# A change to a kernel

A Trainium2 kernel in raw Bass. Each change is traced through the code before it is run; then its result is given, and at the end why.

## The inputs

From the reference program:

~~~python
D_MODEL = 1024
BATCH = 1
SEQ = 256
DEPTH = 2
HEAD_DIM = 64
N_MIX_HEADS = D_MODEL // HEAD_DIM
CONV_WIDTH = D_MODEL // 4
CONV_GROUPS = CONV_WIDTH // HEAD_DIM
RET_HEADS = (N_MIX_HEADS - CONV_GROUPS) // 2
MOBA_HEADS = N_MIX_HEADS - CONV_GROUPS - RET_HEADS
RET_WIDTH = RET_HEADS * HEAD_DIM
MOBA_WIDTH = MOBA_HEADS * HEAD_DIM
IN_COLS = 4 * RET_WIDTH + 3 * MOBA_WIDTH + 3 * CONV_WIDTH
CONV_K = 3
RET_CHUNK = 128
MOBA_BLOCK = 256
MOBA_TOPK = 3
MOBA_Q_CHUNK = 16
REL_BUCKETS = 32
REL_MAX_DIST = 128
ROPE_BASE = 10000.0
D_FF = 256 * ((8 * D_MODEL // 3 + 255) // 256)
DN_ALPHA = (2.0 * DEPTH) ** 0.25
DN_BETA = (8.0 * DEPTH) ** -0.25
LN_EPS = 1e-5
F32 = jnp.float32
CTX_LEN = 256
GRID_W = 64
N_Q_HEADS = 8
N_KV_HEADS = 2
GQA_GROUP = N_Q_HEADS // N_KV_HEADS
Q_WIDTH = N_Q_HEADS * HEAD_DIM
KV_WIDTH = N_KV_HEADS * HEAD_DIM
CONV_WIDTH_2 = D_MODEL - Q_WIDTH
CONV_KERNEL = 31
IN_COLS_2 = Q_WIDTH + 2 * KV_WIDTH + 2 * CONV_WIDTH_2
Q_BLOCK = 128
def setup_inputs(seed=0):
    out = dict(first_inputs(seed))
    for name, value in second_inputs(seed + 1).items():
        if name != "x":
            out[name + "_2"] = value
    return out
def setup_inputs(seed=0):
    import zlib
    import numpy as np
    out = dict(_drawn_inputs(seed))
    spreads = {}
    factors = {'rel_bias': 3.522,
     'q_gain_2': 8.0,
     'k_gain_2': 8.0,
     'conv_b_2': 3.861,
     'ln_g_2': 4.602,
     'ln_b_2': 5.14,
     'beta_attn_2': 5.265,
     'beta_conv_2': 5.383,
     'final_g_2': 2.825}
    for name, (base, spread) in spreads.items():
        noise = np.random.default_rng([zlib.crc32(name.encode()), seed]).standard_normal(out[name].shape)
        drawn = base * np.exp(spread * noise) if base else spread * noise
        out[name] = __import__('jax').numpy.asarray(drawn.astype(out[name].dtype))
    for name, factor in factors.items():
        out[name] = (out[name] * factor).astype(out[name].dtype)
    return out
~~~

## The kernel

This version passes the check below. Parts that the changes do not touch are left out, as marked.

~~~python
from collections import namedtuple
from contextlib import ExitStack
import concourse.bass as bass
import numpy as np
from concourse import mybir
F32 = mybir.dt.float32
I32 = mybir.dt.int32
U32 = mybir.dt.uint32
ALU = mybir.AluOpType
ACT = mybir.ActivationFunctionType
AX = mybir.AxisListType.X
P = 128
D = 1024
S = 256
TT = S // P
DK = D // P
L = 2
HD = 64
RET_H, MOBA_H = 6, 6
# ... lines 20 to 29 left out
CW2, TAPS2 = 512, 31
# ... lines 31 to 34 left out
EH, EK, TOPK = 8, 128, 16
PICKS = EH * TOPK
# ... lines 37 to 39 left out
RING = 8
BESIDE = RING + TT
# ... lines 42 to 56 left out
ROW_AT, TURNS_TAKEN, LAST_USE = ring_plan(256)
NSCALE = 4
TAP_HEADS = 12
# ... lines 60 to 65 stand in the diff
WS = 4
WCOL = 4096
MODS_N, MODP, MODW = 6, 4, D // 4
# ... lines 69 to 77 left out
PER_LAYER = ("inputs_loaded rows_loaded late_rows_loaded stored groups_done dve_step silu_ready gates_loaded stat_ready "
             "root_ready norm_ready xT_ready cols_ready proj_ready conv_in_ready rot_ready qkT_ready max_ready probs_ready "
             "probsT_ready ret_ready conv_ready conv_read pad_ready diag_ready act_in_ready act_out_ready merged_ready "
             "catT_ready mix_read y_scale_ready y_read h_ready picksT_ready keysT_ready score_read up_read conv_done "
             "gelu_done hidden_ready picks_ready rows_used gelu_ready coef_ready weights_spread scaled_rows_used scale_ready "
             "h_copied sums_added down_read").split()
# ... lines 84 to 91 left out
    def of(self, *name):
        return self.at[name]
class Banks:
    def __init__(self, pe, banks):
        self.pe, self.banks, self.i, self.read_out = pe, banks, 0, {}
    def take(self, sem, value):
        b = self.banks[self.i % len(self.banks)]
        self.i += 1
        self.hold(b, sem, value)
# ... lines 101 to 105 left out
        self.banks, self.i = [x for x in self.in_turn() if x != b], 0
    def put_back(self, b):
        self.banks, self.i = [b] + self.in_turn(), 0
    def hold(self, b, sem, value):
        if b in self.read_out:
            self.pe.wait_ge(*self.read_out[b])
        self.read_out[b] = (sem, value)
# ... lines 113 to 126 left out
def program(nc, A, out):
    with ExitStack() as ctx:
        named = {}
        def sem(name):
            return ctx.enter_context(nc.semaphore(name))
# ... lines 132 to 135 left out
        mod_stored = [sem(f"mod_stored{i}") for i in range(2)]
        row_landed = [sem(f"row_landed{i}") for i in range(BESIDE)]
        pair_landed = [sem(f"pair_landed{i}") for i in range(PLACES)]
        first_loaded = [sem(f"first_loaded{i}") for i in range(WS)]
# ... lines 140 to 146 stand in the diff
        mod_loaded = [sem(f"mod_loaded{i}") for i in range(3)]
        mod_bias_loaded = sem("mod_bias_loaded")
        keys_loaded = sem("keys_loaded")
        up_loaded = [sem(f"up_loaded{i}") for i in range(UPS)]
        down_loaded = [sem(f"down_loaded{i}") for i in range(2)]
        left_used = sem("left_used")
        beside_used = sem("beside_used")
        ctx_loaded = sem("ctx_loaded")
        tables_loaded = sem("tables_loaded")
        final_loaded = sem("final_loaded")
        final_ready = sem("final_ready")
        out_stored = sem("out_stored")
        def layer_signals(which):
            return Signals(weights_loaded=[sem(f"weights_loaded{i}_{which}") for i in range(WS)],
                           **{name: sem(f"{name}_{which}") for name in PER_LAYER})
        layers = [layer_signals(l) for l in range(L)]
        first_and_last = [(one.weights_loaded[0].num, one[-1].num) for one in layers]
        def clear_layer(pool, l):
            pool.sem_clear(range(first_and_last[l][0], first_and_last[l][1] + 1))
            pool.sem_inc(cleared, 1)
        mod_dram = nc.dram_tensor("mod_dram", (L, 2, 6 * D), F32, kind="Internal").ap()
        rel_dram = nc.dram_tensor("rel_dram", (MOBA_H, 2 * S - 1), F32, kind="Internal")
        bias_dram = nc.dram_tensor("bias_dram", (P, MOBA_H * 3 * P), F32, kind="Internal").ap()
# ... lines 170 to 178 left out
        X = sbuf("X", [P, TT, D])
        W = sbuf("W", [P, WS, WCOL])
        XT = sbuf("XT", [P, DK, S])
        CT = sbuf("CT", [P, DK, S])
        ROWS = sbuf("ROWS", [P, RING, D])
        H = sbuf("H", [P, TT, D])
# ... lines 185 to 187 left out
        WGT = sbuf("WGT", [P, TT, PICKS])
        DOT = sbuf("DOT", [P, TT, PICKS])
# ... lines 190 to 196 stand in the diff
        COEF = sbuf("COEF", [P, TT, PICKS])
        BASE = sbuf("BASE", [P, 1])
# ... lines 199 to 203 left out
        PS = ctx.enter_context(nc.psum_tensor("PS", [P, 8, 512], F32))
        x_dram = A["x"].rearrange("o (t p) d -> p (o t) d", p=P)
# ... lines 206 to 209 left out
        def wview(name, l, o, n):
            return A[name][:, D * o:D * (o + n)].rearrange("l (p k n) -> l p k n", p=P, k=DK)[l]
# ... lines 212 to 220 left out
        def transposes(pe, s, banks, groups, name, src, n_k, sem_, base, width=P):
# ... lines 222 to 241 left out
        def first_load(sp, c, layer):
            if layer < L:
                name, n = "w_in", 512
                sp.dma_start(wslot(c, DK, n), wview(name, layer, c * 512, n)).then_inc(first_loaded[c], 16)
            else:
                name, o, n = CHUNKS2[c]
                sp.dma_start(wslot(c, DK, n), wview(name, layer - L, o, n)).then_inc(first_loaded[c], 16)
# ... lines 249 to 253 left out
        def small_rows(sp, l):
# ... lines 255 to 259 left out
            for i, name in enumerate(("ln_g_2", "ln_b_2")):
                sp.dma_start(LNR[:, i, :], A[name].rearrange("(o l) n -> l o n", o=1)[l].to_broadcast([P, CW2])).then_inc(gains_loaded, 16)
        def raw_load(sp, l):
            sp.dma_start(RAW[0:3 * FT, :], A["ffn_conv_w"].rearrange("l k (f p) -> l (k f) p", p=P)[l]).then_inc(raw_loaded, 16)
            sp.dma_start(RAW[3 * FT:3 * FT + 6, :], A["conv_w"].rearrange("l k (f p) -> l (k f) p", p=P)[l]).then_inc(raw_loaded, 16)
# ... lines 265 to 286 left out
        def left_in(engine, i):
            slot = left_slot(i)
            beside = (L * 2 * PICKS - LEFT - 1 - slot) // BESIDE + 1
            engine.wait_ge(row_landed[slot], 16 * (beside + (1 if i < RING else 2 + (i - RING) // (RING - 2))))
# ... lines 291 to 325 left out
        def mod_pe(pe, s, banks, groups, g):
# ... lines 327 to 338 left out
            ins.then_inc(s.groups_done, groups.mark("mod", g))
            groups.at["mod", g, "bank"] = b
        def mod_act(act, s, groups, g):
            act.wait_ge(s.groups_done, groups.of("mod", g))
            if g >= 2:
                act.wait_ge(mod_stored[g % 2], 32 * (g // 2))
            nc.scalar.copy(mod_rows_of(g), PS[:, groups.at["mod", g, "bank"], 0:MODW]).then_inc(mod_read, 1)
            act.wait_ge(mod_read, g + 1)
# ... lines 347 to 358 left out
        def stream_buffers(ph, latent):
# ... lines 360 to 379 left out
            AR = ROWS[:].rearrange("p k d -> p (k d)")
# ... lines 381 to 428 left out
        def stream_pe_in(pe, s, banks, groups, B, beside=None, first=0, turned=0):
            for i, (c, t) in enumerate(PROJ2_ORDER):
# ... lines 431 to 438 left out
                matmul_rows(pe, b, (0, n), lambda k: XT[:, k, t * P:(t + 1) * P],
                            lambda k: wslot(c, DK, n)[:, k, :], DK).then_inc(s.groups_done, groups.mark("proj", c, t))
                groups.at["proj", c, t, "bank"] = b
            for j in range(8):
# ... lines 443 to 446 left out
                matmul_rows(pe, b, (0, S), lambda k: wslot(c, DK, 512)[:, k, (j % 4) * P:(j % 4 + 1) * P],
                            lambda k: XT[:, k, :], DK).then_inc(s.groups_done, groups.mark("u", j))
# ... lines 449 to 454 left out
        def context_mixer_pe(pe, s, banks, groups, B, beside):
# ... lines 456 to 507 left out
            for t in range(TT):
                for c in range(2):
# ... lines 510 to 512 left out
                    matmul_rows(pe, b, (0, 512), lambda k: CT[:, 4 + k, t * P:(t + 1) * P],
                                lambda k: wslot(c, DK, 512)[:, 4 + k, :], 4).then_inc(s.groups_done, groups.mark("y", c, t))
# ... lines 515 to 526 left out
            for t in range(TT):
                for c in range(2):
                    b = banks.take(s.mix_read, t * 2 + c + 1)
                    matmul_rows(pe, b, (0, 512), lambda k: CT[:, k, t * P:(t + 1) * P],
                                lambda k: wslot(c, DK, 512)[:, k, :], 4).then_inc(s.groups_done, groups.mark("mix", c, t))
# ... lines 532 to 540 left out
        def peer_pe(pe, s, banks, groups, B, heads, first=0):
# ... lines 542 to 581 left out
        def latent_mixer_pe(pe, s, banks, groups, B, first):
# ... lines 583 to 631 left out
            def product(name, t, c, sem, value):
# ... lines 633 to 636 left out
                b = banks.take(sem, value)
                matmul_rows(pe, b, (0, 512), lambda k: CT[:, k0 + k, t * P:(t + 1) * P],
                            lambda k: wslot(c, DK, 512)[:, k0 + k, :], 4).then_inc(s.groups_done, groups.mark("product", name, t, c))
# ... lines 640 to 708 left out
        def stream_sp(sp, s, groups, B, l, who, beside=None, first=0, left=False, before=None):
# ... lines 710 to 864 left out
        def latent_mixer_act(act, s, groups, B, left):
# ... lines 866 to 875 left out
            def probs_turned(j):
# ... lines 877 to 879 left out
                nc.scalar.copy(B["PT"][:, j % 2, 0:nk], PS[:, b, 0:nk]).then_inc(s.probsT_ready, 1)
# ... lines 881 to 911 left out
            if left:
                act.wait_ge(s.stored, 16)
            for c in range(2):
                b = bank("product", "O", 0, c)
                nc.scalar.activation(H[:, 0, c * 512:(c + 1) * 512], PS[:, b, :], ACT.Copy, scale=ri[:, 0, 0:1]).then_inc(s.y_read, 1)
# ... lines 917 to 928 left out
            for c in range(2):
                b = bank("product", "Y", 1, c)
                nc.scalar.copy(H[:, 1, c * 512:(c + 1) * 512], PS[:, b, :]).then_inc(s.y_read, 1)
# ... lines 932 to 936 left out
            def second_h():
                act.wait_ge(s.score_read, 2 * heads_up_to(HEADS2, TT - 1, EH))
# ... lines 939 to 950 left out
        def copy_h(s, t):
            nc.scalar.copy(h_of(t), H[:, t, :]).then_inc(s.h_copied, 1)
        def softmax_act(act, s, B, t, h0, h1, searched):
            act.wait_ge(s.act_in_ready, searched)
            e = B["EI"][:, 2 + t, h0 * TOPK:h1 * TOPK]
            nc.scalar.activation(e, e, ACT.Exp).then_inc(s.act_out_ready, 1)
# ... lines 957 to 959 left out
        def stream_pool(pool, s, groups, B, left=False):
            if left:
                for i in range(LEFT):
                    if i >= RING:
                        pool.wait_ge(left_used, i - RING + 3)
# ... lines 965 to 1088 left out
        def context_mixer_dve(dve, s, link, norms, groups, B, SRC):
# ... lines 1090 to 1092 left out
            def conv_norm(step):
# ... lines 1094 to 1104 left out
                else:
                    dve.wait_ge(s.conv_read, TT)
                    link(nc.vector.tensor_tensor(B["Y"], B["Y"], LNR[:, 0:1, :].to_broadcast([P, TT, CW2]), ALU.mult))
                    nc.vector.tensor_tensor(B["Y"], B["Y"], LNR[:, 1:2, :].to_broadcast([P, TT, CW2]), ALU.add).then_inc(s.act_in_ready, 1)
# ... lines 1109 to 1134 left out
            for t in range(TT):
                dve.wait_ge(s.y_read, 2 * t + 2)
                for c in range(2):
                    dve.wait_ge(s.groups_done, groups.of("mix", c, t))
                    cols = slice(c * 512, (c + 1) * 512)
                    nc.vector.scalar_tensor_tensor(H[:, t, cols], PS[:, groups.at["mix", c, t, "bank"], :], o_scale[:, t:t + 1],
                                                   H[:, t, cols], ALU.mult, ALU.add).then_inc(s.mix_read, 1)
                dve.wait_ge(s.mix_read, 2 * t + 2)
                link(nc.vector.tensor_tensor(H[:, t, :], H[:, t, :], B["ROW"][0], ALU.mult))
                nc.vector.tensor_tensor(SRC[:, t, :], SRC[:, t, :], H[:, t, :], ALU.add).then_inc(s.merged_ready, 1)
# ... lines 1145 to 1147 left out
                nc.vector.tensor_tensor(H[:, t, :], H[:, t, :], B["ROW"][1], ALU.add).then_inc(s.h_ready, 1)
        def latent_mixer_dve(dve, s, link, norms, groups, B, SRC):
# ... lines 1150 to 1176 left out
            def add_product(name, t, c, scale):
# ... lines 1178 to 1180 left out
                nc.vector.scalar_tensor_tensor(H[:, t, cols], PS[:, groups.at["product", name, t, c, "bank"], :], scale,
                                               H[:, t, cols], ALU.mult, ALU.add).then_inc(s.mix_read, 1)
            def onto_x(t):
                nc.vector.tensor_tensor(SRC[:, t, :], SRC[:, t, :], H[:, t, :], ALU.add).then_inc(s.merged_ready, 1)
# ... lines 1185 to 1188 left out
            def shifted_h(t):
                nc.vector.tensor_tensor(H[:, t, :], H[:, t, :], B["ROW"][1], ALU.add).then_inc(s.h_ready, 1)
# ... lines 1191 to 1239 left out
        def search_for(dve, s, link, B, heads, latent, silus):
# ... lines 1241 to 1253 left out
            def search_keys(t, h0, h1):
                dve.wait_ge(s.score_read, 2 * heads_up_to(heads, t, h1))
# ... lines 1256 to 1355 left out
        with ExitStack() as ph:
            BC = stream_buffers(ph, False)
            CX = sbuf("CX", [P, TT, D], at=ph)
            of_context = Groups()
            AR = ROWS[:].rearrange("p k d -> p (k d)")
            ACCF, HF = (x[:].rearrange("p t d -> p (t d)") for x in (ACC, H))
            CTF, CXF = CT[:].rearrange("p k s -> p (k s)"), CX[:].rearrange("p t d -> p (t d)")
            PIECES = {FRONT: [AR[:, 0:2 * D], AR[:, 2 * D:4 * D], AR[:, 4 * D:6 * D], BC["QKT"][:]],
                      SECOND: [AR[:, 6 * D:8 * D], HF, KV[:], ACCF], TAIL: [CTF, BC["QKT"][:], ACCF, CXF]}
            VF, EIF = (BC[name][:].rearrange("p t n -> p (t n)") for name in ("V", "EI"))
            SCR = BC["BV"][:].rearrange("p h k -> p (h k)")[0:16, :]
            SCS = BC["TF"][:].rearrange("p g k -> p (g k)")[0:16, 0:P]
            REL = BC["TV"][:].rearrange("p g k -> p (g k)")[0:REL_BUCKETS + 1, 0:MOBA_H]
            BUCK = EIF[0:REL_BUCKETS + 1, 0:2 * S - 1]
            RELT = VF[0:MOBA_H, 0:2 * S - 1]
            NB = 3 * P
            HANK = [AR[:, 6 * D + h * NB:6 * D + (h + 1) * NB] for h in range(5)] + [BC["PROJ2"][:, D:D + NB]]
            of_setup = Groups()
            BIAS_BEHIND = 8
            def setup_pe(pe, banks):
# ... lines 1376 to 1384 left out
                nc.tensor.matmul(PS[0:MOBA_H, b, 0:2 * S - 1], REL, BUCK, start=True, stop=True).then_inc(s.groups_done, groups.mark("rel"))
# ... lines 1386 to 1389 left out
            def bias_pe(pe, banks):
                s, groups = layers[0], of_setup
                pe.wait_ge(s.late_rows_loaded, 12 * 16)
                for h in range(MOBA_H):
# ... lines 1394 to 1399 stand in the diff
                        src = bass.AP(rel_dram, h * (2 * S - 1) + first, [[1, P], [1, n]])
                        sp.dma_start(HANK[h][:, o:o + n], src).then_inc(layers[0].late_rows_loaded, 16)
            def bias_act(act):
                s, groups = layers[0], of_setup
                for h in range(MOBA_H):
# ... lines 1405 to 1412 stand in the diff
                sp.dma_start(SCR[8:16, :], A["c_ctx_2"].rearrange("(k p) -> k p", p=P)).then_inc(s.inputs_loaded, 16)
                sp.dma_start(C[:], A["consts"]).then_inc(consts_loaded, 16)
                for g in range(MOD_SETUP):
                    mod_bias(sp, g)
                sp.dma_start(CX[:], ctx_dram).then_inc(ctx_loaded, 16)
                for g in range(MOD_SETUP):
                    mod_load(sp, g)
# ... lines 1420 to 1425 stand in the diff
            def setup_act(act):
                s, groups = layers[0], of_setup
# ... lines 1428 to 1432 left out
                nc.scalar.copy(RELT, PS[0:MOBA_H, groups.at["rel", "bank"], 0:2 * S - 1]).then_inc(s.proj_ready, 1)
                act.wait_ge(s.proj_ready, 1)
                act.dma_start(rel_dram.ap(), RELT).then_inc(s.stored, 16)
# ... lines 1436 to 1439 left out
            def setup_dve(dve):
# ... lines 1441 to 1443 left out
                link(nc.vector.memset(SC, 0.0))
# ... lines 1445 to 1449 left out
                nc.vector.tensor_copy(SC[:, :, 0:2], PS[:, groups.at["sc", "bank"], 0:16].rearrange("p (w k) -> p k w", w=2)).then_inc(s.cols_ready, 1)
            def context_pe_cols(pe, banks):
                s, groups = layers[1], of_context
# ... lines 1453 to 1459 left out
                for g in range(MOD_SETUP):
                    pe.wait_ge(mod_read, g + 1)
# ... lines 1462 to 1466 left out
            def context_dve_cols(dve):
# ... lines 1468 to 1473 left out
                nc.vector.tensor_copy(BC["COLC"][:].rearrange("p j n -> p (j n)"), PS[:, groups.at["cols", "bank"], 0:136]).then_inc(s.cols_ready, 1)
# ... lines 1475 to 1489 left out
            def context_sp(sp):
                s, groups = layers[1], of_context
                setup_sp(sp)
                def beside(late_chunk, gates):
# ... lines 1494 to 1497 left out
                    sp.wait_ge(s.groups_done, groups.of("mod", 2))
                    mod_bias(sp, 3)
                    sp.wait_ge(s.groups_done, groups.of("mod", 3))
# ... lines 1501 to 1503 left out
                    sp.wait_ge(s.groups_done, groups.of("mod", 4))
# ... lines 1505 to 1509 left out
                stream_sp(sp, s, groups, BC, 0, 1, beside, first=1)
# ... lines 1511 to 1515 left out
                sp.dma_start(cx_dram, CXF).then_inc(s.stored, 16)
                sp.wait_ge(s.h_ready, TT)
                mod_load_piece(sp, 6, 2)
                sp.wait_ge(s.stored, 16)
                mod_load_piece(sp, 6, 3)
                sp.wait_ge(s.groups_done, groups.of("mod", 5))
                mod_bias(sp, 6)
                mod_load(sp, 7)
# ... lines 1524 to 1530 stand in the diff
                sp.wait_ge(s.groups_done, groups.of("mod", 6))
                mod_bias(sp, 7)
                mod_load(sp, 9)
                sp.wait_ge(s.groups_done, groups.of("mod", 7))
                mod_bias(sp, 8)
                mod_load(sp, 10)
                sp.wait_ge(s.groups_done, groups.of("mod", 8))
                mod_bias(sp, 9)
                mod_load(sp, 11)
                sp.wait_ge(s.groups_done, groups.of("mod", 9))
                mod_bias(sp, 10)
                sp.wait_ge(s.groups_done, groups.of("mod", 10))
# ... lines 1543 to 1554 stand in the diff
                    mod_act(act, s, groups, MOD_SETUP + i)
                setup_act(act)
                stream_act_in(act, s, groups, BC, S, beside, rooted=TT)
# ... lines 1558 to 1568 stand in the diff
                setup_dve(dve)
                dve.wait_ge(consts_loaded, 16)
                dve.wait_ge(ctx_loaded, 16)
# ... lines 1572 to 1576 left out
                for t in range(TT):
                    stream_dve_norm(dve, s, norms, BC, CX, t)
                context_dve_cols(dve)
                dve.wait_ge(layers[0].stored, 16)
                stream_dve_in(dve, s, link, norms, groups, BC, CX, 0, False, 0, turned=TT)
                context_mixer_dve(dve, s, link, norms, groups, BC, CX)
                search_keys, search_pairs, softmax_tail = search_for(dve, s, link, BC, HEADS, False, 1)
                for t in range(TT):
                    for h0, h1 in HEADS[t]:
                        search_keys(t, h0, h1)
                    search_pairs(t, 0, EH)
                for t in range(TT):
                    softmax_tail(t, 0, EH, t)
            def context_pool(pool):
                s, groups = layers[1], of_context
                pool.wait_ge(consts_loaded, 16)
                stream_pool(pool, s, groups, BC)
        with ExitStack() as ph:
            PROJ = sbuf("PROJ1", [P, TT, QKV1], at=ph)
            DEC = sbuf("DEC", [P, RET_H, 3 * P], at=ph)
            BIAS = G[:].rearrange("p (h n) -> p h n", h=MOBA_H)
# ... lines 1598 to 1602 left out
            SUM = sbuf("SUM1", [P, 2, 2 * MOBA_H], at=ph)
# ... lines 1604 to 1626 left out
            def up_half(i, half):
                s, o = (2 + half, 2) if i % UPS == 0 else (UPS - 1 - i % UPS, 2 * half)
                return W[:, s, o * D:o * D + DK * 2 * P].rearrange("p (k n) -> p k n", k=DK)
            PROJ_CH = [(o, min(512, QKV1 - o)) for o in range(0, QKV1, 512)]
            CONV_CH = [(QKV1, 512), (QKV1 + 512, 256)]
# ... lines 1632 to 1637 stand in the diff
            PROJ_ORDER = [(c, t) for t in range(TT) for c in range(3)] + [(c, t) for c in range(3, NPC) for t in range(TT)]
            TURNS = {0: 0, 2: 1}
            of_first = [Groups() for _ in range(L)]
            def first_pe(pe):
                for l in range(L):
                    s, groups = layers[l], of_first[l]
                    banks = Banks(pe, [0, 1, 2, 3])
                    if l == 0:
# ... lines 1646 to 1652 stand in the diff
                    b = banks.take(s.cols_ready, 1)
                    nc.tensor.transpose(PS[:, b, 0:3 * FT + 6], RAW[:], ident[0:3 * FT + 6, 0:3 * FT + 6]).then_inc(
                        s.groups_done, groups.mark("cols"))
                    for i, (c, t) in enumerate(PROJ_ORDER):
                        n = PROJ_CH[c][1]
                        if i in TURNS:
# ... lines 1659 to 1661 left out
                            for j in range(2):
                                b = banks.take(s.xT_ready, u * 2 + j + 1)
                                for k in range(4):
                                    o = (4 * j + k) * P
                                    ins = nc.tensor.transpose(PS[:, b, k * P:(k + 1) * P], X[:, u, o:o + P], ident)
# ... lines 1667 to 1673 left out
                        matmul_rows(pe, b, (0, n), lambda k: XT[:, k, t * P:(t + 1) * P],
                                    lambda k: wslot(c % WS, DK, n)[:, k, :], DK).then_inc(
                            s.groups_done, groups.mark("proj", c, t))
                        groups.at["proj", c, t, "bank"] = b
                    for j in range(6):
# ... lines 1679 to 1683 left out
                        matmul_rows(pe, b, (0, S), lambda k: wslot(c % WS, DK, n)[:, k, (j % 4) * P:(j % 4 + 1) * P],
                                    lambda k: XT[:, k, :], DK).then_inc(s.groups_done, groups.mark("u", j))
# ... lines 1686 to 1743 left out
                    for t in range(TT):
                        for c in range(2):
# ... lines 1746 to 1748 left out
                            matmul_rows(pe, b, (0, 512), lambda k: CT[:, k, t * P:(t + 1) * P],
                                        lambda k: wslot(c, DK, 512)[:, k, :], DK).then_inc(
                                s.groups_done, groups.mark("mix", c, t))
                            groups.at["mix", c, t, "bank"] = b
                    for t in range(TT):
# ... lines 1754 to 1761 left out
                        if t == 1:
                            pe.wait_ge(beside_used, 2 * PICKS * l + EARLY + TURNED + (RET_H + MOBA_H) * PER_HEAD + LATE)
# ... lines 1764 to 1795 left out
            def first_sp(sp):
                for l in range(L):
                    s, groups = layers[l], of_first[l]
                    if l == 0:
                        sp.wait_ge(cleared, 1)
                        sp.wait_ge(layers[1].act_out_ready, 1 + TT)
                        sp.wait_ge(layers[1].weights_spread, TT)
                    else:
                        sp.wait_ge(cleared, 2)
                        sp.wait_ge(layers[0].stored, 16)
                    def load(c):
                        name, o, n = ("w_in", *IN_CH[c]) if c < 8 else ("w_out", (c - 8) * 512, 512)
                        sp.dma_start(wslot(c % WS, DK, n), wview(name, l, o, n)).then_inc(s.weights_loaded[c % WS], 16)
# ... lines 1809 to 1814 stand in the diff
                        load(c)
                        if c == 4 and l + 1 < L:
                            raw_load(sp, l + 1)
                    up_v = A["w_up"].rearrange("l (f h p k n) -> l f h p k n", h=2, p=P, k=DK, n=2 * P)[l]
# ... lines 1819 to 1829 left out
                    sp.wait_ge(s.groups_done, groups.of("ms", MOBA_H - 1))
# ... lines 1831 to 1833 left out
                    if l == L - 1:
                        sp.wait_ge(s.act_in_ready, MOBA_H)
# ... lines 1836 to 1856 left out
                    if l == 0:
                        sp.wait_ge(beside_used, 2 * PICKS)
                        sp.dma_start(cs_dram[l], PROD[:]).then_inc(s.stored, 16)
            def first_act(act):
# ... lines 1861 to 1863 left out
                def x_turned(l, t):
                    for j in range(2):
                        b = bank(l, "xT", t, j)
                        nc.scalar.copy(XT[:, 4 * j:4 * j + 4, t * P:(t + 1) * P], PS[:, b, :].rearrange("p (k s) -> p k s", k=4)
                                       ).then_inc(layers[l].xT_ready, 1)
# ... lines 1869 to 1881 stand in the diff
                            x_turned(l, TURNS[i])
                        o, n = PROJ_CH[c]
                        b = bank(l, "proj", c, t)
                        nc.scalar.copy(PROJ[:, t, o:o + n], PS[:, b, 0:n]).then_inc(s.proj_ready, 1)
                        if l and i == 0:
                            h_in_psum(l)
                    for j in range(6):
                        b = bank(l, "u", j)
                        nc.scalar.copy(CONV[:, j, :], PS[:, b, 0:S]).then_inc(s.conv_in_ready, 1)
# ... lines 1891 to 1893 left out
                    for j in range(3):
                        b = bank(l, "mqk", j)
                        nc.scalar.copy(MT(2 * j), PS[:, b, 0:S])
                        nc.scalar.copy(MT(2 * j + 1), PS[:, b, S:2 * S]).then_inc(s.qkT_ready, 1)
                    for j in range(3):
                        b = bank(l, "rqk", j)
                        nc.scalar.copy(RT[:, 2 * j:2 * j + 2, :].rearrange("p k s -> p (k s)"), PS[:, b, :]).then_inc(s.qkT_ready, 1)
                    root(act, s, TT * RET_H, 0, 1.0 / HD, 0)
                    for i in range(MOBA_H):
# ... lines 1903 to 1905 left out
                        nc.scalar.activation(PR[:, i % 2, P:3 * P], PR[:, i % 2, P:3 * P], ACT.Exp, bias=NM[:, 2 * i + 1:2 * i + 2],
                                             accum_out=SUM[:, 0, MOBA_H + i:MOBA_H + i + 1]).then_inc(s.probs_ready, 1)
                    for name, k0 in (("yT", 0), ("oT", 3)):
                        for j in range(2):
                            b = bank(l, name, j)
                            n = 2 - j
                            nc.scalar.copy(CT[:, k0 + 2 * j:k0 + 2 * j + n, :].rearrange("p k s -> p (k s)"), PS[:, b, 0:n * S]).then_inc(s.catT_ready, 1)
                    for t in range(TT):
                        root(act, s, 1, 1 + t, 1.0, 0)
                    for t in range(TT):
                        for j in range(2):
                            b = bank(l, "x1T", t, j)
                            nc.scalar.copy(XT[:, 4 * j:4 * j + 4, t * P:(t + 1) * P], PS[:, b, :].rearrange("p (k s) -> p k s", k=4)
                                           ).then_inc(s.xT_ready, 1)
                    def hidden(i, r):
                        act.wait_ge(s.groups_done, of_first[l].of("up", i, 0))
                        act.wait_ge(s.conv_done, max(i, 1))
                        nc.scalar.copy(APAD[:, r, :, 2:2 + S], PS[:, 2 * r, :].rearrange("p (j s) -> p j s", j=2)).then_inc(s.up_read, 1)
                        act.wait_ge(s.conv_done, i + 2)
                        nc.scalar.activation(HC[:, r], HC[:, r], ACT.Gelu).then_inc(s.gelu_done, 1)
                    for i in range(PAIRS):
                        if i == len(DOTS) - 1:
                            act.wait_ge(beside_used, 2 * PICKS * l + PICKS)
                            nc.scalar.activation(DOT[:, 0, :], DOT[:, 0, :], ACT.Gelu).then_inc(s.gelu_ready, 1)
                        hidden(i, i % 2)
                    for t in range(TT):
                        root(act, s, 1, 3 + t, 1.0, 0)
                        if t == 0 and l + 1 < L:
                            act.wait_ge(cleared, 2)
# ... lines 1935 to 1937 left out
            def first_dve(dve):
                def columns(l):
                    dve.wait_ge(layers[l].groups_done, of_first[l].of("cols"))
                    nc.vector.tensor_copy(COLS[:], PS[:, 0, 0:3 * FT + 6]).then_inc(layers[l].cols_ready, 1)
                for l in range(L):
                    s, groups = layers[l], of_first[l]
                    link = dve_chain(dve, s)
# ... lines 1945 to 1951 stand in the diff
                            beside_in(dve, l, m)
                            nc.vector.tensor_tensor_reduce(beside_slot(l, m), beside_slot(l, m), h, 1.0, 0.0, ALU.mult, ALU.add,
                                                           DOT[:, 0, m:m + 1]).then_inc(beside_used, 1)
                        taken["dots"] += n
                    def sums(n):
                        for m in range(taken["sums"], taken["sums"] + n):
                            slot, coef, total = beside_slot(l, PICKS + m), COEF[:, 0, m:m + 1], H[:, 0, :] if l else PROD[:]
# ... lines 1959 to 1962 left out
                                dve.wait_ge(beside_used, 2 * PICKS * l + PICKS + m)
                                nc.vector.scalar_tensor_tensor(total, slot, coef, total, ALU.mult, ALU.add).then_inc(beside_used, 1)
# ... lines 1965 to 1971 stand in the diff
                    qr = QROT.rearrange("p t (h d) -> p t h d", h=12)
                    for half, (f1, f2, op) in enumerate(((cos, sin, ALU.subtract), (sin, cos, ALU.add))):
# ... lines 1974 to 1979 left out
                    dots(TURNED, in_psum)
# ... lines 1981 to 2041 left out
                    dve.wait_ge(s.groups_done, groups.of("pv", MOBA_H - 1))
# ... lines 2043 to 2046 left out
                    def norm(t, halves, i, rows):
# ... lines 2048 to 2059 left out
                        nc.vector.tensor_tensor(X[:, t, :], X[:, t, :], PROJ[:, 1, rows:rows + D], ALU.add).then_inc(s.h_ready, 1)
# ... lines 2061 to 2105 left out
                    for t in range(TT):
                        if t:
                            sums(PICKS - (LEFT if l else 0) - taken["sums"])
# ... lines 2109 to 2112 left out
                        if t == 0 and l + 1 < L:
                            dve.wait_ge(cleared, 2)
                            columns(l + 1)
                        if l + 1 == L:
                            latent_dve_head(dve, t)
            def first_pool(pool):
                for l in range(L):
                    fetches = 2 * PICKS - (LEFT if l else 0)
# ... lines 2121 to 2132 stand in the diff
                                pool.wait_ge(layers[0].stored, 16)
                            clear_layer(pool, 1 - l)
                        if l * 2 * PICKS + n >= BESIDE:
# ... lines 2136 to 2140 left out
        AR = ROWS[:].rearrange("p k d -> p (k d)")
        KX = AR[:, 0:2 * D].rearrange("p (t d) -> p t d", t=TT)
        KS = AR[:, 2 * D:4 * D].rearrange("p (t d) -> p t d", t=TT)
        KGATE = AR[:, 4 * D:5 * D]
        KVS = AR[:, 5 * D:5 * D + TT * 2 * KVW].rearrange("p (t n) -> p t n", t=TT)
        KD = AR[:, 6 * D:6 * D + TT * 2 * KVW].rearrange("p (t h c d) -> p t h c d", t=TT, h=KVH, c=2)
# ... lines 2147 to 2152 left out
        def keys_pe_rows(pe, s, banks, groups):
            pe.wait_ge(s.norm_ready, 2 * TT)
            transposes(pe, s, banks, groups, "kxT", lambda t, k: KS[:, t, k * P:(k + 1) * P], DK, s.xT_ready, 8)
        def keys_pe_proj(pe, s, banks, groups):
            pe.wait_ge(s.xT_ready, 12)
            for t in range(TT):
                b = banks.take(s.proj_ready, 4 + t + 1)
                matmul_rows(pe, b, (0, 2 * KVW), lambda k: XT[:, k, t * P:(t + 1) * P], lambda k: KW[:, k, :], DK).then_inc(
# ... lines 2161 to 2165 left out
        def keys_sp(sp, s, B):
            sp.wait_ge(s.picks_ready, TT * EH)
            sp.wait_ge(s.stored, 16)
# ... lines 2169 to 2182 left out
        def keys_act_proj(act, s, groups):
            for t in range(TT):
                act.wait_ge(s.groups_done, groups.of("kproj", t))
                nc.scalar.copy(KVS[:, t, :], PS[:, groups.at["kproj", t, "bank"], 0:2 * KVW]).then_inc(s.proj_ready, 1)
        def keys_act_turn(act, s, groups, B):
            act.wait_ge(s.groups_done, groups.of("kT", 0))
            nc.scalar.copy(B["KTC"][:, 1], PS[:, groups.at["kT", 0, "bank"], :].rearrange("p (k s) -> p k s", k=KVH)).then_inc(s.qkT_ready, 1)
# ... lines 2190 to 2230 left out
        with ExitStack() as ph:
# ... lines 2232 to 2235 left out
            def latent_pe(pe):
                for l in range(L):
                    s, groups = layers[l], of_layer[l]
                    if l == 0:
                        pe.wait_ge(cleared, 3)
# ... lines 2241 to 2251 left out
                    for n in range(TT * PICKS):
# ... lines 2253 to 2268 left out
                        if l + 1 < L and n == NEXT_COLS:
                            ahead = Banks(pe, [2, 3, 4, 5])
                            ahead.read_out = dict(banks.read_out)
                            pe.wait_ge(cleared, 4)
# ... lines 2273 to 2283 left out
            def latent_sp(sp):
                for l in range(L):
# ... lines 2286 to 2291 left out
                    sp.wait_ge(cleared, 3 + l)
# ... lines 2293 to 2305 left out
                for t in range(TT):
                    sp.wait_ge(final_ready, t + 1)
                    sp.dma_start(out_dram[:, t, :], X[:, t, :]).then_inc(out_stored, 16)
                sp.wait_ge(out_stored, 16 * TT)
            def latent_act_head(act):
                act.wait_ge(cleared, 3)
                stream_act_head(act, layers[0], of_layer[0], B, 0)
            def latent_act(act):
                for l in range(L):
# ... lines 2315 to 2321 left out
                    for n in range(TT * PICKS):
# ... lines 2323 to 2337 left out
                        if l + 1 < L and n == NEXT_ROOT:
                            act.wait_ge(cleared, 4)
# ... lines 2340 to 2346 left out
                        nc.scalar.activation(DOT[:, t, one], DOT[:, t, one], ACT.Gelu).then_inc(s.gelu_ready, 1)
                        act.wait_ge(s.weights_spread, group_of(n) + 1)
                        act.wait_ge(s.gelu_ready, n + 1)
                        nc.scalar.activation(COEF[:, t, one], DOT[:, t, one], ACT.Copy, scale=WGT[:, t, one]).then_inc(s.coef_ready, 1)
# ... lines 2351 to 2356 left out
            def latent_dve_head(dve, t):
                if t == 0:
                    dve.wait_ge(cleared, 3)
# ... lines 2360 to 2368 left out
            def latent_dve(dve):
                def final(t):
# ... lines 2371 to 2373 left out
                    nc.vector.scalar_tensor_tensor(X[:, t, :], X[:, t, :], r[:, 0:1], FG[:], ALU.mult, ALU.mult).then_inc(final_ready, 1)
                for l in range(L):
# ... lines 2376 to 2383 left out
                    def onto_stream(t):
# ... lines 2385 to 2388 left out
                        nc.vector.tensor_tensor(X[:, t, :], X[:, t, :], ACC[:, t, :], ALU.add).then_inc(s.sums_added, 1)
# ... lines 2390 to 2393 left out
                    for n in range(TT * PICKS):
                        t, m = divmod(n, PICKS)
                        if m == 0:
                            dve.wait_ge(s.h_copied, t + 1)
# ... lines 2398 to 2414 left out
                        if l + 1 < L and n == NEXT_STAT:
                            dve.wait_ge(cleared, 4)
# ... lines 2417 to 2515 left out
def chunked(given):
    w = {n: by_chunk(given[n], [512] * (given[n].shape[-1] // 512)) for n in ("w_out", "w_o_2", "peer_wq_2")}
    mod = given["w_mod_2"].reshape(L, DK, P, MODS_N, MODP, MODW)
# ... lines 2519 to 2547 left out
~~~

## The check

Each version is built for the chip and then run in the instruction-level simulator with its race detector on. The run must end, and the outputs must be finite and agree with the reference within bounds. A version can fail by a data race, a semaphore race, a deadlock, NaN or inf, wrong values, a read of memory that it has not written, or a refusal by the build. The simulator fills memory that was never written with NaN and refuses most reads of bytes that still belong to an earlier tile.

## Change 1, to the kernel above

~~~diff
--- before.py
+++ after.py
@@ -60,6 +60,7 @@
 def taps_at(i):
     return range(TAPS2 * i // TAP_HEADS, TAPS2 * (i + 1) // TAP_HEADS)
 LEFT = 26
+SC_AT = 2 * HD + P + 3 * CW2
 LEFT_FIRST, LEFT_SECOND = 5, 8
 FOUND = [(0, 0, 1), (0, 1, 2)] + [(t, 2 * q, 2 * q + 2) for t in range(TT) for q in range(4) if t + q]
 UPS = 3
@@ -140,7 +141,7 @@
         raw_loaded = sem("raw_loaded")
         small_loaded = sem("small_loaded")
         gains_loaded = sem("gains_loaded")
-        x_loaded = sem("x_loaded")
+        bias_stored = sem("bias_stored")
         cleared = sem("cleared")
         consts_loaded = sem("consts_loaded")
         mod_read = sem("mod_read")
@@ -190,7 +191,7 @@
         ONE = sbuf("ONE", [1, 32])
         G = sbuf("G", [P, MOBA_H * 3 * P])
         RAW = sbuf("RAW", [3 * FT + 6, P])
-        SC = DOT[:].rearrange("p t n -> p (t n)").rearrange("p (k m) -> p k m", k=DK)
+        SC = G[:, SC_AT:SC_AT + DK * 32].rearrange("p (k m) -> p k m", k=DK)
         XF = X[:].rearrange("p t d -> p (t d)")
         MODB = XF[0:1, 0:D]
         MODS = XF[:, D:D + 2 * MODW].rearrange("p (i n) -> p i n", i=2)
@@ -1394,6 +1395,8 @@
                     b = banks.take(s.score_read, h + 1)
                     nc.tensor.matmul(PS[:, b, 0:NB], flip, HANK[h], start=True, stop=True).then_inc(s.groups_done, groups.mark("bias", h))
                     groups.at["bias", h, "bank"] = b
+                pe.wait_ge(s.score_read, MOBA_H)
+                banks.read_out.clear()
             def bias_sp(sp):
                 for h in range(MOBA_H):
                     for first, n, o in ((P, P, 0), (0, 2 * P, P)):
@@ -1405,8 +1408,8 @@
                     act.wait_ge(s.groups_done, groups.of("bias", h))
                     nc.scalar.copy(HANK[h], PS[:, groups.at["bias", h, "bank"], 0:NB]).then_inc(s.score_read, 1)
                 act.wait_ge(s.score_read, MOBA_H)
-                act.dma_start(bias_dram[:, 0:5 * NB], AR[:, 6 * D:6 * D + 5 * NB]).then_inc(s.stored, 16)
-                act.dma_start(bias_dram[:, 5 * NB:6 * NB], HANK[5]).then_inc(s.stored, 16)
+                act.dma_start(bias_dram[:, 0:5 * NB], AR[:, 6 * D:6 * D + 5 * NB]).then_inc(bias_stored, 16)
+                act.dma_start(bias_dram[:, 5 * NB:6 * NB], HANK[5]).then_inc(bias_stored, 16)
             def setup_sp(sp):
                 s = layers[0]
                 sp.dma_start(SCR[0:8, :], A["c_2"].rearrange("o (k p) -> (o k) p", p=P)).then_inc(s.inputs_loaded, 16)
@@ -1420,6 +1423,7 @@
                 small_rows(sp, 0)
                 for c in range(WS):
                     first_load(sp, c, L)
+                raw_load(sp, 0)
                 sp.wait_ge(s.groups_done, of_setup.of("mod", MOD_SETUP - 1))
                 mod_bias(sp, MOD_SETUP)
                 mod_load(sp, MOD_SETUP)
@@ -1524,7 +1528,7 @@
                 sp.wait_ge(s.groups_done, groups.of("pq", TT - 1, 1))
                 mod_load(sp, 8)
                 mod_stored_to(sp, 5)
-                sp.dma_start(X[:], x_dram).then_inc(x_loaded, 16)
+                sp.dma_start(X[:], x_dram).then_inc(ctx_loaded, 16)
                 sp.wait_ge(s.groups_done, groups.of("ps", TT - 1, 1, 1))
                 sp.wait_ge(layers[0].stored, 16)
                 bias_sp(sp)
@@ -1543,12 +1547,12 @@
                 mod_bias(sp, 11)
                 for c in (0, 1):
                     first_load(sp, c, 0)
-                sp.wait_ge(layers[0].stored, 3 * 16)
-                raw_load(sp, 0)
                 sp.wait_ge(s.groups_done, groups.of("mod", 11))
                 for c in (2, 3):
                     first_load(sp, c, 0)
                 mod_stored_to(sp, 11)
+            def first_h_in_psum(act, l):
+                nc.scalar.copy(PS[:, 6:8, :].rearrange("p n d -> p (n d)"), H[:, l, :]).then_inc(layers[l].h_copied, 1)
             def context_act(act):
                 s, groups = layers[1], of_context
                 def beside(i):
@@ -1558,11 +1562,15 @@
                 act.wait_ge(consts_loaded, 16)
                 context_mixer_act(act, s, groups, BC, beside)
                 for g in range(MOD_BESIDE, L * MODS_N):
+                    if g == L * MODS_N - 2:
+                        for t in range(TT):
+                            softmax_act(act, s, BC, t, 0, EH, 1 + t + 1)
+                    if g == L * MODS_N - 1:
+                        act.wait_ge(cleared, 1)
+                        first_h_in_psum(act, 0)
                     mod_act(act, s, groups, g)
                     if g == BIAS_BEHIND:
                         bias_act(act)
-                for t in range(TT):
-                    softmax_act(act, s, BC, t, 0, EH, 1 + t + 1)
                 mod_stored_to(act, L * MODS_N - 1)
             def context_dve(dve):
                 s, groups = layers[1], of_context
@@ -1632,6 +1640,7 @@
             IN_CH = PROJ_CH + CONV_CH
             NPC = len(PROJ_CH)
             EARLY, TURNED, PER_HEAD, LATE = 42, 6, 2, 24
+            BEFORE_COLUMNS = 6
             DOTS = [8, 12, 12]
             SUMS = [[15] * 8, [13] * 3 + [12] * 5]
             BEHIND = 2
@@ -1646,7 +1655,7 @@
                         pe.wait_ge(cleared, 1)
                         pe.wait_ge(layers[1].act_out_ready, 1 + TT)
                         pe.wait_ge(layers[1].weights_spread, TT)
-                        pe.wait_ge(x_loaded, 16)
+                        pe.wait_ge(ctx_loaded, 2 * 16)
                     else:
                         pe.wait_ge(cleared, 2)
                     pe.wait_ge(raw_loaded, 16 * 2 * (l + 1))
@@ -1809,6 +1818,7 @@
                     last = [("proj", c, 1) for c in range(NPC)]
                     if l == 0:
                         sp.dma_start(DEC[:].rearrange("p h n -> p (h n)"), A["decay"]).then_inc(tables_loaded, 16)
+                        sp.wait_ge(bias_stored, 2 * 16)
                         sp.dma_start(G[:], bias_dram).then_inc(tables_loaded, 16)
                     for c in range(4, 10):
                         sp.wait_ge(s.groups_done, groups.of(*last[c - 4]))
@@ -1869,13 +1879,12 @@
                 def h_in_psum(l):
                     if l:
                         act.wait_ge(layers[l - 1].down_read, 2 * TT)
-                    nc.scalar.copy(PS[:, 6:8, :].rearrange("p n d -> p (n d)"), H[:, l, :]).then_inc(layers[l].h_copied, 1)
+                    first_h_in_psum(act, l)
                 for l in range(L):
                     s = layers[l]
                     if l == 0:
                         act.wait_ge(cleared, 1)
                         act.wait_ge(layers[1].weights_spread, TT)
-                        h_in_psum(l)
                         x_turned(l, 0)
                     for i, (c, t) in enumerate(PROJ_ORDER):
                         if i in TURNS and TURNS[i]:
@@ -1945,7 +1954,6 @@
                     if l == 0:
                         dve.wait_ge(cleared, 1)
                         nc.vector.tensor_scalar(ALPHAI[:], ident, ALPHA, None, ALU.mult)
-                        columns(l)
                     taken = {"dots": 0, "sums": 0}
                     def dots(n, h):
                         for m in range(taken["dots"], taken["dots"] + n):
@@ -1965,7 +1973,10 @@
                         taken["sums"] += n
                     in_psum = PS[:, 6:8, :].rearrange("p n d -> p (n d)")
                     dve.wait_ge(s.h_copied, 1)
-                    dots(EARLY, in_psum)
+                    if l == 0:
+                        dots(BEFORE_COLUMNS, in_psum)
+                        columns(l)
+                    dots(EARLY - taken["dots"], in_psum)
                     dve.wait_ge(s.proj_ready, TT * NPC)
                     cos, sin = (angles(c).to_broadcast([P, TT, 12, 32]) for c in (C_COS1, C_SIN1))
                     qk = PROJ[:, :, 0:2 * RW].rearrange("p t (h d) -> p t h d", h=12)
@@ -2121,12 +2132,13 @@
                     for n in range(fetches):
                         if l == 0 and n == 2:
                             pool.wait_ge(raw_loaded, 16 * 2)
-                            pool.wait_ge(layers[1].groups_done, of_context.of("mod", L * MODS_N - 1))
+                            pool.wait_ge(layers[1].groups_done, of_context.of("mod", 9))
+                            pool.wait_ge(mod_read, 10)
                             clear_layer(pool, 0)
                         if l == 0 and n in (0, 2):
                             pool.wait_ge(layers[1].picks_ready, 1 + n // 2)
-                        if l == 0 and n == RING:
-                            pool.wait_ge(layers[1].groups_done, of_context.of("mod", 9))
+                        if l == 0 and n == 6:
+                            pool.wait_ge(bias_stored, 2 * 16)
                         if n == PICKS + 40:
                             pool.wait_ge(layers[l].groups_done, of_first[l].of("mix", 1, TT - 1))
                             if l:
~~~

### Trace

1. The diff, hunk by hunk.
- `SC_AT` = 2*64 + 128 + 3*512 = 1792.
- `x_loaded` goes and `bias_stored` comes.
- `SC` moves from `DOT` to `G`.
- `bias_pe` gains a wait on layer 0 `score_read` and `banks.read_out.clear()`.
- The two bias stores count on `bias_stored`.
- `raw_load(sp, 0)` moves into setup.
- The X load counts on `ctx_loaded`.
- The old wait for `stored` 48 goes.
- `first_h_in_psum` runs on ACT before `mod_act` of group 11, writing banks 6 and 7. Both `softmax_act` calls move before group 10.
- `BEFORE_COLUMNS` = 6. PE waits for `ctx_loaded` 32.
- SP waits for `bias_stored` before loading `G`.
- The first-phase ACT calls the shared helper for later layers only.
- `columns(0)` follows six dots.
- Pool clears layer 0 after mod 9 and `mod_read` 10. At n = 6 it waits for `bias_stored` 32, and the n = 8 wait goes.

2. Is the new `SC` in bounds? `DK * 32` is 256, so it spans columns 1792 to 2047 of the 2304 in `G`. The `memset(SC, 0.0)` and the `tensor_copy` into it go through the name `SC`, as the printed setup shows, so the moved bytes are written before use. The preceding 1792 columns look sized for the small rows; their declarations are left out.

3. Can the load of `G` overtake a mod matmul that reads `SC`? SP waits for `groups.of("mod", 11)` in `context_sp`. Only later, in `first_sp`, does it issue `sp.dma_start(G[:], bias_dram)`. That group's increment sits on the last matmul, and the Trainium skill on TensorE says matmuls complete in program order. This closes. `DOT` is now free for early dots, so a dot result written before mod 11 no longer damages `SC`.

4. `bias_dram` is written by two ACT DMAs, 16 each. The wait is `bias_stored >= 32`, the full sum, with no third producer. The read of `bias_dram` is ordered.

5. Does the clear of layer 0 meet a pending wait or increment? ACT runs `mod_act` 8, then `bias_act`, which waits for `score_read` 6, then `mod_act` 9, which makes `mod_read` 10. Pool waits for that before `clear_layer(pool, 0)`, so the bias copies and ACT's wait lie before it. `late_rows_loaded` 192 was waited for by PE before the bias matmuls. The stores no longer use layer 0 `stored`, so their late completion cannot land on it after the clear.

6. PE's own wait, `pe.wait_ge(s.score_read, MOBA_H)`, must also precede the clear. Pool waits for group mod 9, which PE issues after the bias block if that block follows mod 8 on PE as on ACT. PE's call site is left out. Within that order, all later takes would have named `layers[0].score_read`; `read_out.clear()` removes those stale waits.

7. Does `clear()` also drop a protection that is still needed? The six bias entries are covered by `score_read` 6. Mod 8's bank was read by ACT before `bias_act`. Other entries depend on the bank list. With eight banks in turn, mods 6, 7, 8 and six bias takes are nine takes, which cover every bank if nothing stands between them. The list itself is not printed.

8. The older waits on `layers[0].stored` for 16 sit in `context_sp` before `bias_sp` and in `context_dve` before the mixer. SP's must pass for the HANK loads to happen, hence before mod 9. DVE's must pass before `picks_ready` 1, which Pool awaits at n = 0. Both precede the clear.

9. Deadlock? ACT before group 10 needs `act_in_ready`, from DVE's search, which takes no mod 10 result. Before group 11 ACT needs `cleared` 1. Pool needs mod 9, `mod_read` 10, `raw_loaded` 32 and `picks_ready` 1, none of which needs mod 11. Raw loads are issued in setup with no wait on Pool. The chain ends.

10. Is `H` final when ACT copies it at group 11? DVE produced it with `h_ready` long before the searches. Softmax waits for the searches, and ACT passes both softmax calls before this copy. What PE had written in banks 6 and 7 has then been read by DVE too. The increment of `layers[0].h_copied` follows `cleared` 1, so it survives the clear.

11. Can a mod group lie in bank 6 or 7 at that moment? Mod 10 has been read by `mod_act` 10, which waits for `mod_read`. Mod 11 may be written by PE while ACT writes 6:8. This is safe only if its bank is another one. `context_pe`'s bank list and sequence are left out, so no collision follows from the printed code.

12. The softmax move has a second effect. PE's first-phase wait for `act_out_ready` 3 formerly implied that all mod rows had been read, and now implies only through group 9. PE then transposes `RAW` into bank 0 and X into banks 1 to 3. Mods 10 and 11 must not be unread in the bank used at that point. Again the allocation is unseen. This remains the main open risk.

13. Pool rows 2 to 5 are now fetched after mod 9, not mod 11. The load order shows mod 9 reusing mod 6's place after group 6. Chunks 0 and 1 are loaded to `W` after mod 10, chunks 2 and 3 after mod 11, which places 10 and 11 in `W`. Ring slots are then free. Slots 6 and 7 hold `AR[:, 6D:6D+1920]`, and n = 6 waits for both stores. Slots 8 and 9 come after mod 9 by the n = 2 wait on the same queue.

14. Is `HANK[5]`, in `PROJ2`, overwritten during its store? SP issues the `DEC` load before its `bias_stored` wait, and ACT may write `PROJ` after `columns`, which needs only rows 0 to 5, all fetched before the n = 6 wait. A DMA's issue order on ACT is not completion, as the Trainium skill's DMA page states. Whether `DEC` or `PROJ1` covers those columns depends on the order in `stream_buffers`, which is left out. An overlap is possible, not shown.

15. `ctx_loaded` reaching 32: the X load is issued after group pq, which depends on DVE having passed its `ctx_loaded` 16. The full 32 therefore covers both loads, and the earlier wait cannot be met by X. The MODS rows in X are guarded by `mod_stored_to(sp, 5)`.

16. Columns: DVE performs six dots at rows 0 to 5, then copies bank 0. PE's take of bank 0 waits for `cols_ready` 1. The six dots need `h_copied` 1 and rows from Pool, neither of which needs the columns. `dots(EARLY - taken["dots"])` gives 36 for layer 0 and 42 for layer 1, so totals are unchanged at 42 and `beside_used` counts hold. RAW has its own buffer, and its next load for layer 1 still follows c = 4.

17. Ranking: the possible faults are a PSUM race on mod 10's or mod 11's bank (steps 11 and 12) and the `HANK[5]` overwrite (step 14), both resting on unseen placement. Everything that is printed closes. The riskiest new access is the H copy into banks 6 and 7, ordered against earlier readers by softmax's `act_in_ready` wait and by `act.wait_ge(cleared, 1)`. The forecast is a narrow pass, with a data race as the alternative.

Verdict before the run: it passes the check (chance of passing: 56 in 100).

### Result

The version failed with a data race.

~~~text
PsumBankConflict: PSUM bank conflict (core 0): PE WRITE(PS) and the earlier Activation READ(PS) both use PSUM bank 2, partitions 0-31, and nothing orders them: the earlier instruction is Activation instruction #152 and engine PE is only synchronized with Activation instructions through #151.
Prior Instruction I-7326 : ACT TensorCopy wait:S[mod_stored0]>=160 out=[dt.float32@V_set:[[512, 128], [1, 256]]] in=[dt.float32@PS_set+1024:[[4096, 128], [1, 256]]]  update:S[mod_read]++1
Current Instruction I-1213 :  PE Matmult out=[dt.float32@PS_set+1024:[[4096, 128], [1, 128]]] in=[dt.float32@C_set:[[528, 128], [1, 128]], dt.float32@X_set+512:[[2048, 128], [1, 128]]] start_tensor_calc=True stop_tensor_calc=True is_transpose=True tile_size=(128, 128) tile_position=(0, 0) 
Prior Instruction Traceback:
  File 
~~~

## Trying a fix

Step 12 found it: ACT instruction #152 is `mod_act` of group 10 (`mod_stored0` 160), reading bank 2; PE's transpose I-1213 writes that bank. PE must wait for `mod_read` 12. Step 14's `HANK[5]` store likewise lost its `stored` 48 guard, so PE and the `DEC` load wait for `bias_stored`.

~~~diff
--- before.py
+++ after.py
@@ -1657,4 +1657,6 @@
                         pe.wait_ge(layers[1].weights_spread, TT)
                         pe.wait_ge(ctx_loaded, 2 * 16)
+                        pe.wait_ge(mod_read, L * MODS_N)
+                        pe.wait_ge(bias_stored, 2 * 16)
                     else:
                         pe.wait_ge(cleared, 2)
@@ -1818,6 +1820,6 @@
                     last = [("proj", c, 1) for c in range(NPC)]
                     if l == 0:
+                        sp.wait_ge(bias_stored, 2 * 16)
                         sp.dma_start(DEC[:].rearrange("p h n -> p (h n)"), A["decay"]).then_inc(tables_loaded, 16)
-                        sp.wait_ge(bias_stored, 2 * 16)
                         sp.dma_start(G[:], bias_dram).then_inc(tables_loaded, 16)
                     for c in range(4, 10):
~~~

`mod_read` 12 follows every mod copy on ACT, so groups 10 and 11 are both read before PE reuses banks 0 to 3. Neither that copy nor the bias stores need first-phase PE work, so no cycle appears. The remaining risk is a fault hidden behind this one: mod 11 in bank 6 or 7, or a buffer whose order came through the later softmax. Bank 2 for mod 10 makes the former less likely. Chance of passing: 77 in 100.

The patched version passed the check.

The run confirms that `mod_read` 12 cures the bank 2 race, but it does not test either `bias_stored` edit alone, and the patched version was not run on a chip. Those edits guess that `HANK[5]` shares bytes with `DEC` or `PROJ`, whose layout is left out. PE's `bias_stored` wait may be more order than needed. The patch gives up any overlap of PE's first turns with copies 10 and 11. A wait before each reused bank would serve too.

## Why change 1 failed

The deciding rule, in the message and in the Trainium skill's PSUM page, is that a TensorE write and a ScalarE read of one bank and quadrant need an order. Before the change the wait for `act_out_ready` gave it, since both softmax calls came behind every mod copy; the fresh `Banks` of `first_pe` has an empty `read_out` and gave none. If the two overlap, a chip reports a collision and the read mostly returns wrong data; a late read gets X's transpose instead of modulation values.

The trace in hindsight. Step 12 found the lost order and left it as an open risk: "Again the allocation is unseen." Its "X into banks 1 to 3" is loose: the halves of X's first row block take banks 1 and 2. Step 17 turned the risk into "a narrow pass". Its "Everything that is printed closes" is false, and it named the `H` copy the riskiest access. It was assumed that groups 10 and 11 might sit outside banks 0 to 3, which no printed line promised. The printed code already showed that `cleared` 1 and `act_out_ready` 3, at the head of `first_pe`, cover the mod copies only through group 9, that is `mod_read` 10. `first_h_in_psum` before `mod_act` 11 needs that group outside banks 6 and 7, which makes a low bank more likely still.

Step 14 says ACT may write `PROJ` "after `columns`". The fourth take is likely bank 3, so the first product need not wait for `cols_ready`. Its suspicion about the `HANK[5]` store is answered in the patched version by the two `bias_stored` waits. Whether the bytes overlap was not shown by a run, and the layout is not printed.

Step 13's claim that chunk order "places 10 and 11 in `W`" is inference.

To carry over. When work whose semaphore another engine awaits is moved earlier in its queue, list the instructions it used to follow, and check that each read or write among them that conflicts with the other engine's later work is still ordered by another wait. A phase that starts with an empty `read_out` adds no such wait for the PSUM reads of the phase before.
